# A change to a kernel

A Trainium2 kernel in Tile. Each change is traced through the code before it is run; then its result is given, and at the end why.

## The inputs

From the reference program:

~~~python
D_MODEL = 1024
BATCH = 1
SEQ = 256
DEPTH = 2
PLE_DIM = 256
N_HEADS = 16
HEAD_DIM = 64
ATT_DIM = N_HEADS * HEAD_DIM
NSA_KV_HEADS = 4
NSA_KV_DIM = NSA_KV_HEADS * HEAD_DIM
CMP_BLOCK = 32
CMP_STRIDE = 16
CMP_HIDDEN = 256
SEL_BLOCK = 64
SEL_TOPN = 16
WINDOW = 512
NSA_Q_BLOCK = 64
NSA_PROJ = ATT_DIM + 6 * NSA_KV_DIM + 3 * N_HEADS
MOBA_KV_HEADS = 4
MOBA_KV_DIM = MOBA_KV_HEADS * HEAD_DIM
MOBA_BLOCK = 256
MOBA_TOPK = 3
MOBA_Q_BLOCK = 16
N_GROUPS = 4
EXPERTS_PER_GROUP = 8
N_EXPERTS = N_GROUPS * EXPERTS_PER_GROUP
TOPK_IN_GROUP = 2
D_EXPERT = 128
NORM_EPS = 1e-6
FORCED_SCORE = 1e9
DEPTH_2 = 1
D_MIX = D_MODEL
D_POOL = D_MIX // 2
D_ATTN = D_MIX - D_POOL
POOL_WINDOWS = (2, 4, 8, 16)
N_POOL_GROUPS = len(POOL_WINDOWS)
POOL_GROUP_DIM = D_POOL // N_POOL_GROUPS
N_HEADS_2 = D_ATTN // HEAD_DIM
DILATION_PAIRS = ((128, 1), (512, 4), (2048, 16))
Q_BLOCK = 128
D_PROJ_IN = D_POOL + 3 * D_ATTN
D_FF = 2816
N_MOD = 9
EPS = 1e-6
_drawn_inputs = setup_inputs
def setup_inputs(seed=0):
    out = dict(first_inputs(seed))
    for name, value in second_inputs(seed + 1).items():
        if name != "x":
            out[name + "_2"] = value
    return out
def setup_inputs(seed=0):
    import zlib
    import numpy as np
    out = dict(_drawn_inputs(seed))
    spreads = {}
    factors = {'ln_ple': 2.721,
     'a_ck_pos': 4.009,
     'k_norm_shared': 3.111,
     'b_q_norm': 2.934,
     'moe_b_expert': 3.181,
     'b_ada_2': 4.014,
     'g_ffn1_2': 8.0,
     'g_mix_2': 6.733,
     'pool_scale_2': 8.0,
     'g_ffn2_2': 8.0}
    for name, (base, spread) in spreads.items():
        noise = np.random.default_rng([zlib.crc32(name.encode()), seed]).standard_normal(out[name].shape)
        drawn = base * np.exp(spread * noise) if base else spread * noise
        out[name] = jnp.asarray(drawn.astype(out[name].dtype))
    for name, factor in factors.items():
        out[name] = (out[name] * factor).astype(out[name].dtype)
    return out
~~~

## The kernel

This version passes the check below. Parts that the changes do not touch are left out, as marked.

~~~python
from contextlib import ExitStack, nullcontext
import numpy as np
import concourse.bass as bass
import concourse.tile as tile
from concourse import mybir
F32 = mybir.dt.float32
F32R = mybir.dt.float32r
BF16 = mybir.dt.bfloat16
I32 = mybir.dt.int32
AF = mybir.ActivationFunctionType
OP = mybir.AluOpType
AX = mybir.AxisListType
P = 128
T = 256
D = 1024
KT = 8
EPS = 1e-6
BIG = 1e30
CAP = 32
K = dict(
    raw=9,
    e=7,
    w4=5,
    load_at=[1, 1],
    over_at=1,
    defer=0,
    kinds='rwwrererrrrwrr',
    mid='e',
    recycle=0,
    aside=4,
    aside_ple=1,
    norm_a=1,
# ... lines 33 to 39 stand in the diff
    sw='svvv',
    hp={'rstd': 30, 'silu': 200, 'qn': 100, 'finish': 300, 'split': 60, 'gain': 200},
    keep=[0, 0],
    xlo='g',
    wlo='v',
    head={'nsa': 0, 'ple': 1, 'moba': 0, 'mixer': 1},
    split_first=1,
    w1_early=1,
# ... lines 48 to 52 left out
class Packed:
    def __init__(self):
        self.at, self.n, self.parts = {}, 0, []
    def add(self, name, a):
        a = np.ascontiguousarray(a, dtype=np.float32).reshape(P, -1)
        self.at[name] = (self.n, a.shape[1])
        self.n += a.shape[1]
        self.parts.append(a)
    def array(self):
        return np.ascontiguousarray(np.concatenate(self.parts, axis=1))
def shape_constants():
# ... lines 64 to 66 left out
    c.add("ident", np.eye(P))
    c.add("first_gain", np.zeros((P, KT)))
# ... lines 69 to 76 left out
    c.add("iota", np.tile(np.arange(256)[None], (P, 1)))
    slopes = (2.0 ** (-8.0 * np.arange(1, 17) / 16)).astype(np.float32)
    c.add("slope", np.tile(slopes[None], (P, 1)))
    half = (np.arange(P) // 64)[:, None]
    inv = (np.float64(0.125) / slopes).astype(np.float32)
    c.add("qsc", inv[2 * np.arange(8)[None] + half])
    slopes2 = (2.0 ** (-np.arange(1.0, 9.0))).astype(np.float32)
    inv2 = (0.125 / slopes2).astype(np.float32)
    c.add("qsc2", inv2[2 * np.arange(4)[None] + half])
    mult = ((dist <= 128).astype(np.float32) + (dist % 4 == 0) + (dist % 16 == 0)) * (dist >= 0)
# ... lines 87 to 115 left out
def lay_out(inp):
    a = {k: np.asarray(v) for k, v in inp.items()}
    c, m, _, _ = shape_constants()
# ... lines 119 to 140 left out
    bias = np.concatenate([a["moe_b_group"], np.full((2, 4), -BIG, np.float32), a["moe_b_expert"]], axis=1)
# ... lines 142 to 171 left out
class Block:
    def __init__(self, ctx, tc, A, out, c_at, m_at, s_at, dbg=None):
        self.tc, self.nc, self.A, self.out = tc, tc.nc, A, out
# ... lines 175 to 179 left out
        self.split_p = pool("split", 4)
# ... lines 181 to 183 left out
        self.st = pool("stat", 2)
# ... lines 185 to 197 left out
    def engine(self, c):
        return dict(v=self.nc.vector, g=self.nc.gpsimd)[c]
# ... lines 200 to 205 left out
    def w4(self, shape, dtype=F32):
        t = self.w4p.tile(shape, dtype, tag="w4", name="w4")
        return t
# ... lines 209 to 211 left out
    def psa(self, shape):
        t = self.pa.tile(shape, F32, tag="a", name="a")
        return t
    def psb(self, shape):
        t = self.pb.tile(shape, F32, tag="b", name="b")
        return t
    def c(self, name, lo=0, hi=None):
        o, n = self.c_at[name]
        return self.consts[:, o + lo:o + (n if hi is None else hi)]
    def s(self, name, lo=0, hi=None):
        o, n = self.s_at[name]
        return self.small[:, o + lo:o + (n if hi is None else hi)]
    def inline(self, ins, line="tail"):
        self.tc.stamp_issue_order_token(ins.ins, line)
        return ins
    def copy(self, out, in_, scale=None):
        self.flip ^= 1
        if scale is not None and self.flip:
            self.nc.scalar.activation(out, in_, AF.Identity, scale=scale)
        elif scale is not None:
            self.nc.vector.tensor_scalar(out, in_, scale, None, op0=OP.mult)
        elif self.flip:
            self.nc.scalar.activation(out, in_, AF.Copy)
        else:
            self.nc.vector.tensor_copy(out, in_)
    def unit(self, name, off, n, parts=1):
        src = self.A[name]
        r = self.raw.tile([P, 2048], F32, tag="raw", name="raw")
        m = n // parts
        for i in range(parts):
# ... lines 242 to 244 left out
    def halves(self, raw, n, k):
        nc = self.nc
        m = n // 2
        for i in range(2):
            hi = self.split_p.tile([P, 1024], F32R, tag="hi", name="hi")
            lo = self.split_p.tile([P, 1024], F32R, tag="lo", name="lo")
            pieces = 2 if self.fine and not i else 1
            for j in range(pieces):
                o = m // pieces
                sl, at = slice(j * o, j * o + o), slice(i * m + j * o, i * m + j * o + o)
                eng = nc.vector if self.aside == 0 or j < pieces - 1 else nc.gpsimd
                with self.ahead_by("split"):
                    nc.scalar.activation(hi[:, sl], raw[:, at], AF.Copy)
                    eng.tensor_tensor(lo[:, sl], raw[:, at], hi[:, sl], op=OP.subtract)
            self.fine = False
            self.aside = max(self.aside - 1, 0)
            yield (i * (k // 2), hi[:, :m].rearrange("p (k n) -> p k n", k=k // 2),
                   lo[:, :m].rearrange("p (k n) -> p k n", k=k // 2))
    def parts(self, hi, lo, src, engine=None):
        self.nc.scalar.activation(hi, src, AF.Copy)
        (engine or self.nc.vector).tensor_tensor(lo, src, hi, op=OP.subtract)
    def mm3(self, out, l, r, start, stop, **kw):
        mm = self.nc.tensor.matmul
        mm(out, l[0], r[0], start=start, stop=False, **kw)
        mm(out, l[0], r[1], start=False, stop=False, **kw)
        mm(out, l[1], r[0], start=False, stop=stop, **kw)
    def rsqrt(self, y, v, n):
        nc = self.nc
# ... lines 273 to 288 stand in the diff
    def square_new(self, ci, t):
        if ci + t == 0:
# ... lines 291 to 297 stand in the diff
            if self.squares is not None:
                ss = self.squares[:, tiles[0]:tiles[0] + n]
            else:
                ss = self.stat([P, n, 2], "ss")
                for half in range(2):
# ... lines 303 to 311 stand in the diff
        for j in range(2):
            for t in range(2):
                self.nc.tensor.transpose(ps[:, j, t * P:(t + 1) * P], src[:, t, (2 * k + j) * P:(2 * k + j + 1) * P],
                                         self.ident)
        return ps
    def gained_T(self, gains, head):
        nc = self.nc
        if not head:
            outs = [(self.e([P, KT, T], F32R), self.e([P, KT, T], F32R)) for _ in gains]
            ps = [self.psb([P, 2, T]) for _ in range(KT // 2)]
            for t in range(2):
                for kk in range(KT):
                    nc.tensor.transpose(ps[kk // 2][:, kk % 2, t * P:(t + 1) * P], self.h[:, t, kk * P:(kk + 1) * P],
                                        self.ident)
            for g, (hi, lo) in zip(gains, outs):
                for kk in range(KT):
                    p = ps[kk // 2][:, kk % 2]
                    self.last = nc.scalar.activation(hi[:, kk], p, AF.Identity, scale=g[:, kk:kk + 1])
                    nc.vector.scalar_tensor_tensor(lo[:, kk], p, g[:, kk:kk + 1], hi[:, kk], op0=OP.mult, op1=OP.subtract)
            return outs
        with self.ahead_by("gain"):
            outs = [(self.e([P, KT, T], F32R), self.e([P, KT, T], F32R)) for _ in gains]
            ps = [[self.psb([P, 4, P]) for _ in range(2)] for _ in range(2)]
            def evacuate(t, g, hi, lo):
                sl = slice(t * P, (t + 1) * P)
                for kk in range(KT):
                    p, by = ps[t][kk // 4][:, kk % 4], g[:, kk:kk + 1]
                    self.last = nc.scalar.activation(hi[:, kk, sl], p, AF.Identity, scale=by)
                    nc.vector.scalar_tensor_tensor(lo[:, kk, sl], p, by, hi[:, kk, sl], op0=OP.mult, op1=OP.subtract)
            for t in range(2):
                for kk in range(KT):
                    nc.tensor.transpose(ps[t][kk // 4][:, kk % 4], self.h[:, t, kk * P:(kk + 1) * P], self.ident)
# ... lines 344 to 348 left out
    def modulated_T(self, gain, shift, fill, head=True):
        nc = self.nc
        hi, lo = self.e([P, KT, T], F32R), self.e([P, KT, T], F32R)
        r = [None, None]
        with self.ahead_by("mod"):
            if head:
                for t in range(2):
                    sl = slice(t * P, (t + 1) * P)
                    r[t] = self.rstd([t])
# ... lines 358 to 361 left out
                    pr = self.psa([P, P])
# ... lines 363 to 373 left out
        for rows, ps in self.copies:
# ... lines 375 to 377 left out
    def dense(self, x, name, widths, put, off=0, K=KT, tail=False, between=(), first=None, after=None, head=False):
        for ci, w in enumerate(widths):
# ... lines 380 to 385 left out
            for u in range(K // 4):
                if first:
                    parts = first.pop(0)
                else:
                    parts = self.halves(self.unit(name, off, 4 * w), 4 * w, 4)
# ... lines 391 to 408 left out
        ps = [self.psb([P, 2, T]) for _ in range(2)]
# ... lines 410 to 423 left out
        sl = slice(ci * 512, ci * 512 + 512)
# ... lines 425 to 475 left out
    def put_k(self, idx, ps, gain):
        nc = self.nc
        for hf, eng in ((0, "s"), (1, "v")):
            sl = slice(64 * hf, 64 * hf + 64)
            dst = self.KB[idx // 4][sl, idx % 4:idx % 4 + 2, hf, :]
# ... lines 481 to 486 left out
    def softmax_T(self, j, kb, QT, slopes, dist, mult, gate):
        nc = self.nc
        with self.ahead_by("soft"):
# ... lines 490 to 520 left out
            pT = self.pp_p.tile([P, 2, 3 * P], F32, tag="pT", name="pT")
# ... lines 522 to 528 left out
    def attend(self, oT, pT, v, start, stop):
        mm = self.nc.tensor.matmul
# ... lines 531 to 534 left out
    def compress(self, two):
# ... lines 536 to 568 left out
        nc.scalar.activation(x2, x2, AF.Tanh, scale=float(np.sqrt(2.0 / np.pi)))
        nc.vector.scalar_tensor_tensor(x2, x2, 1.0, hid, op0=OP.add, op1=OP.mult)
        ps = self.psb([P, 2, P])
# ... lines 572 to 577 left out
        for f in range(2):
            nc.scalar.activation(hk[:, f, :, 0:16], ps[:, f, 0:64].rearrange("p (g n) -> p g n", g=4), AF.Copy,
                                 scale=0.5)
# ... lines 581 to 594 left out
        ss = self.stat([P, 1], "kcs")
        nc.scalar.activation(junk, pk, AF.Square, accum_out=ss)
# ... lines 597 to 602 left out
        ps = self.psb([P, 4, 32])
# ... lines 604 to 608 left out
    def compressed_softmax(self, c, QT, gates, PC):
        nc = self.nc
        pT = self.psb([P, 2, T])
# ... lines 612 to 636 left out
    def nsa(self):
        nc = self.nc
        first = [self.unit("w_a_in", 0, 2048, 2)]
# ... lines 640 to 643 left out
        first = [self.halves(raw, 2048, 4) for raw in first]
# ... lines 645 to 663 left out
        def put_win(ci, t, ps):
# ... lines 665 to 670 left out
            nc.scalar.activation(g, g, AF.Tanh, scale=0.5)
            nc.vector.tensor_scalar(g, g, 0.5, 0.5, op0=OP.mult, op1=OP.add)
        compress = self.compress(two)
        off = self.dense(x, "w_a_in", [512], put_sel, off, after=lambda: next(compress))
        next(compress)
        self.KB = [self.keys() for _ in range(2)]
        self.k_T(0, ks, self.s("a_k_norm1"))
        kw = self.w4([P, 2, 256])
# ... lines 679 to 681 left out
        QT = self.e([P, 8, T])
        aT = None
        def pair(j):
            g = j // 2
            oT = self.psb([P, T])
            for br in range(2):
                pT = self.softmax_T(j, self.KB[br][:, g], QT, self.slopes, self.c("dist"), None,
                                    gates[:, :, 2 * j:2 * j + 2, 1 + br])
                self.attend(oT, pT, lambda t, hh: V[:, br, t, 64 * g:64 * g + 64], br == 0, False)
# ... lines 691 to 694 left out
            self.parts(aT[0][:, j], aT[1][:, j], oT)
        self.ada_start()
        q = [self.w4([P, 2, 512]) for _ in range(2)]
# ... lines 698 to 703 left out
        aT = (self.e([P, KT, T], F32R), self.e([P, KT, T], F32R))
        for j in range(8):
            pair(j)
            if j == K["norm_a"]:
                self.q_norm(q[1])
            if j == K["early_a"]:
                self.q_T(QT, 1, q[1], qg)
                self.compressed_softmax(1, QT, gates, PC)
# ... lines 712 to 717 stand in the diff
        xk, xq = self.gained_T([self.s("kv_norm"), self.s("ln_mix1")], K["head"]["moba"])
        r = self.rstd()
        k = self.w4([P, 2, 256])
        V = self.e([P, 2, 256])
        def put_kv(ci, t, ps):
            self.copy(k[:, t], ps[:, 0:256], r[:, t:t + 1])
            self.copy(V[:, t], ps[:, 256:512], r[:, t:t + 1])
        self.dense(xk, "w_kv", [512], put_kv, head=K["head"]["moba"])
# ... lines 726 to 728 left out
        QT = self.e([P, 8, T])
        off = 0
        q = [self.w4([P, 2, 512]) for _ in range(2)]
# ... lines 732 to 736 left out
        aT = (self.e([P, KT, T], F32R), self.e([P, KT, T], F32R))
        for j in range(8):
            g = j // 2
            oT = self.psb([P, T])
            pT = self.softmax_T(j, self.KB[0][:, g], QT, self.slopes, self.c("dist"), None, None)
            self.attend(oT, pT, lambda t, hh: V[:, t, 64 * g:64 * g + 64], True, True)
            self.parts(aT[0][:, j], aT[1][:, j], oT)
            if j == K["norm_b"]:
                self.q_norm(q[1])
            if j == K["early_b"]:
                self.q_T(QT, 1, q[1], qg)
# ... lines 748 to 756 stand in the diff
            o, n = self.m_at["tri"]
            nc.sync.dma_start(tri, self.A["mixc"][:, o:o + n])
            nc.vector.tensor_copy(self.tri, tri)
            self.eoff = self.cp.tile([P, 32], BF16, name="eoff")
            nc.vector.tensor_scalar(self.eoff, self.c("iota", 0, 32), CAP / P, None, op0=OP.mult)
        bias = self.stat([P, 40], "rb", bufs=1)
        b = self.A["bias"]
        nc.sync.dma_start(bias, bass.AP(tensor=b.tensor, offset=b.offset + 40 * i, ap=[[0, P], [1, 40]]))
        wr = self.s(f"router{i}").rearrange("p (k n) -> p k n", n=40)
        nc.gpsimd.tensor_tensor(wr, wr, self.s(f"ln_ffn{i}")[:, :, None].to_broadcast([P, KT, 40]), op=OP.mult)
        t = dict(bias=bias, wr=wr)
        for name, shape, dt in (("L", [P, 2, 40], F32), ("gm", [P, 2, 8], F32), ("gi", [P, 2, 8], mybir.dt.uint32),
                                ("geq", [P, 2, 4], F32), ("le", [P, 2, 4, 8], F32), ("top", [P, 2, 8], F32),
                                ("ix", [P, 2, 8], mybir.dt.uint32), ("fx", [P, 2, 2], F32), ("OH", [P, 2, 2, 32], F32),
                                ("Mb", [P, 2, 32], BF16), ("sl", [P, 2, 2, 32], F32), ("slot", [P, 2, 2], F32),
                                ("over", [P, 2, 2], F32), ("rr2", [P, 2], F32)):
            t[name] = self.stat(shape, name, dt, bufs=1)
# ... lines 774 to 833 stand in the diff
        nc.vector.reciprocal(w[:, :, 0], den)
        nc.vector.tensor_tensor(w[:, :, 1], w[:, :, 0], ex, op=OP.mult)
        pc = self.psb([P, 32])
        for t in range(2):
            nc.tensor.matmul(pc, self.ones_b, Mb[:, t], start=(t == 0), stop=(t == 1))
        full = self.stat([P, 32], "full", bufs=1)
        nc.vector.tensor_scalar(full, pc, CAP + 0.5, None, op0=OP.is_ge)
        n_full = self.stat([P, 1], "nfull", bufs=1)
        nc.vector.tensor_reduce(n_full, full, axis=AX.X, op=OP.add)
        n_full_i = self.stat([P, 1], "nfulli", I32, bufs=1)
        nc.vector.tensor_copy(n_full_i, n_full)
        first = self.next_full(full)
        return w, full, n_full_i, first
# ... lines 847 to 853 stand in the diff
        ahead, held = {}, []
        pending = [(gq, pp, u) for gq in range(4) for pp in range(2) for u in range(4)]
        def pump(kind):
            if hold:
                held.append(kind)
            elif pending:
                load(*pending.pop(0), dict(r="raw", e="e", w="w4")[kind])
        hold = []
        kept = [] if K["defer"] else [(K["load_at"][0] + (K["load_at"][1] > 1), 0, 0)]
        def load(gq, pp, u, where="raw"):
            at = (4 * (8 * i + 2 * gq + pp) + u) * P * 2048
            if where == "w4":
                src = self.A["moe_gu"]
                wg = []
                for kk in range(2):
                    t = self.w4([P, 4, 256])
                    nc.sync.dma_start(t, bass.AP(tensor=src.tensor, offset=src.offset + at + kk * 1024,
                                                 ap=[[2048, P], [256, 4], [1, 256]]))
                    wg.append(t)
            elif where == "e":
                t = self.e([P, 2, 4, 256])
                src = self.A["moe_gu"]
                nc.sync.dma_start(t, bass.AP(tensor=src.tensor, offset=src.offset + at,
                                             ap=[[2048, P], [1024, 2], [256, 4], [1, 256]]))
                wg = [t[:, kk] for kk in range(2)]
            else:
                t = self.unit("moe_gu", at, 2048).rearrange("p (k x n) -> p k x n", k=2, x=4)
                wg = [t[:, kk] for kk in range(2)]
            ahead[gq, pp, u] = where, wg
# ... lines 883 to 888 stand in the diff
            st[gq] = [G, G1, None, [], None]
        def slots(gq, tiles=(0, 1)):
# ... lines 891 to 900 stand in the diff
            pv = self.psb([P, 2, n])
            for pp in range(2):
                for t in range(2):
                    for c in range(2):
                        nc.tensor.matmul(pv[:, pp], G1[t][:, c, pp * P:(pp + 1) * P], rw[:, t, c], start=(t + c == 0),
                                         stop=(t + c == 2))
                        yield
            sv = self.stat([P, 2, 2], "sv")
            if K["sv"]:
                nc.vector.tensor_reduce(sv, pv.rearrange("p q (h c) -> p q c h", h=2), axis=AX.X, op=OP.add)
            else:
                nc.vector.tensor_copy(sv, pv)
            rr = self.stat([P, 2, 2], "rr")
            nc.vector.tensor_scalar(rr[:, 0], sv[:, :, 0], 0.5, None, op0=OP.mult)
            nc.vector.tensor_tensor(rr[:, 1], sv[:, :, 0], rr[:, 0], op=OP.mult)
            st[gq][4] = sv, rr
            yield
        def gather_tile(gq, k, ps, t):
            G = st[gq][0]
# ... lines 920 to 927 stand in the diff
                self.copy(st[gq][2][:, 2 * k + j], ps[:, j], gain[:, 2 * k + j:2 * k + j + 1])
        def gather(gq, k):
            ps = self.psb([P, 2, 256])
            for t in range(2):
                gather_tile(gq, k, ps, t)
        def gate_up(gq, pp, u, beside=None, bank=None):
            _, _, xg, pgs, _ = st[gq]
            if u == 0:
                pgs.append((bank or self.psa)([P, 2, P]))
            where, wg = ahead.pop((gq, pp, u))
            for kk in range(2):
                k = 2 * u + kk
                for x in range(4):
                    o = pp * P + 32 * x
                    mm = nc.tensor.matmul(pgs[pp][32 * x:32 * x + 32], xg[:, k, o:o + 32], wg[kk][:, x],
                                          start=(k == 0), stop=(k == KT - 1))
                    if gq == 3 and pp:
                        inline(mm)
                    if beside and x % K["svx"] == 0:
                        next(beside, None)
            if where == "raw" and kept and (gq, pp, u) >= kept[0]:
                kept.clear()
            elif where == "raw" or where == "e" and K["recycle"]:
                pump(where[0])
        def weights_down(q8):
            wd = []
            for n in range(2):
                for y in range(2):
                    d = self.split_p.tile([P, 2, 512], F32, tag=("hi", "lo")[y], name="wd")
                    nc.sync.dma_start(d, self.A["moe_dn"][2 * q8 + y, n])
                    wd.append(d)
            return wd
        def finish(gq, pp, wd):
            G, _, _, pgs, (sv, rr) = st[gq]
            with self.ahead_by("finish"):
                pv = self.psb([P, T])
                for t in range(2):
                    nc.tensor.transpose(pv[:, t * P:(t + 1) * P], G[:, t, pp * P:(pp + 1) * P].bitcast(F32), self.ident)
                GT = self.wk.tile([P, T], F32R, tag="GT", name="GT")
                nc.scalar.activation(GT, pv, AF.Copy)
                cw = sv[:, pp, 1:2]
                pg = pgs[pp]
                hb = self.wk.tile([P, P], F32, tag="hb", name="hb", bufs=1)
                nc.scalar.activation(hb, pg[:, 0], AF.Tanh, scale=rr[:, 0, pp:pp + 1])
                nc.vector.scalar_tensor_tensor(hb, hb, 1.0, pg[:, 0], op0=OP.add, op1=OP.mult)
                nc.vector.scalar_tensor_tensor(hb, hb, rr[:, 1, pp:pp + 1], pg[:, 1], op0=OP.mult, op1=OP.mult)
                pt = self.psb([P, P])
                nc.tensor.transpose(pt, hb, self.ident)
# ... lines 976 to 987 left out
        inline = lambda ins: self.inline(ins, f"tail{i}")
        def token_parts(pp):
            G = st[3][0]
# ... lines 991 to 997 left out
        def hidden(gq, pp):
# ... lines 999 to 1006 left out
            with self.ahead_by("finish"):
                pt = self.psb([P, P])
# ... lines 1009 to 1028 left out
        def combine_half(back, n):
            for t in range(2):
# ... lines 1031 to 1034 left out
                inline(self.add_h(n, t, ps))
        def last_group(back, values):
            list(values)
            first_hidden = hidden(3, 0)
            next(first_hidden)
            gate_up(3, 1, 0, None, self.psb)
            gate_up(3, 1, 1)
            hT = next(first_hidden)
# ... lines 1043 to 1045 left out
            GT = [token_parts(pp) for pp in range(2)]
# ... lines 1047 to 1049 left out
            self.gate_first = [list(self.halves(self.unit("w_gate", i * D * D, 2048), 2048, 4))]
            second_hidden = hidden(3, 1)
            next(second_hidden)
            acc = [[self.psa([P, 512]) for _ in range(2)] for _ in range(2)]
            def gathered(pp, n, t):
                for part in range(2):
                    inline(nc.tensor.matmul(acc[t][n], GT[pp][:, t * P:(t + 1) * P], y[pp][part][:, n * 512:(n + 1) * 512],
                                            start=(pp + part == 0), stop=(pp + part == 2)))
            with self.ahead_by("finish"):
                for n in range(2):
                    gathered(0, n, 0)
                hT = next(second_hidden)
                for n in range(2):
                    gathered(0, n, 1)
                y.append(down_products(3, 1, wd[3, 1], hT))
                for t in range(2):
                    for n in range(2):
                        gathered(1, n, t)
                        inline(self.add_h(n, t, acc[t][n]))
        def combine(back):
            with self.ahead_by("combine"):
                for n in range(2):
                    for t in range(2):
                        ps = self.psa([P, 512])
                        for b, (GT, y) in enumerate(back):
                            nc.tensor.matmul(ps, GT[:, t * P:(t + 1) * P], y[:, n * 512:(n + 1) * 512],
                                             start=(b == 0), stop=(b == len(back) - 1))
                        self.add_h(n, t, ps)
        OH, Mb, slot, over, L, gm, top, r = (tab[n] for n in ("OH", "Mb", "slot", "over", "L", "gm", "top", "rr2"))
        def x_hi(half, t):
            sl = slice(half * 512, half * 512 + 512)
# ... lines 1081 to 1087 stand in the diff
                pump(kind)
            for t in range(2):
                x_hi(0, t)
            slots_start(0)
            for g in steps:
                next(g)
        wd = {}
        def load_down(gq, pp):
            wd[gq, pp] = weights_down(8 * i + 2 * gq + pp)
        def step():
            next(steps[0])
        def step_wd():
            step()
            x_hi(1, 0)
            load_down(0, 0)
        none = lambda: None
        between = [start, none, step, none, step_wd]
# ... lines 1105 to 1145 stand in the diff
        for k in range(4):
            gather_tile(0, k, first[k], 1)
# ... lines 1148 to 1153 stand in the diff
            nc.vector.tensor_copy(rw[:, :, :, 0], rb)
            nc.vector.tensor_tensor(rw[:, :, :, 2], rb, rw[:, :, :, 0], op=OP.subtract)
            nc.vector.tensor_copy(rw[:, :, :, 1], w)
            nc.vector.tensor_tensor(rw[:, :, :, 3], w, rw[:, :, :, 1], op=OP.subtract)
        else:
            nc.vector.tensor_copy(rw[:, :, :, 0], r[:, :, None].to_broadcast([P, 2, 2]))
            nc.vector.tensor_copy(rw[:, :, :, 1], w)
        over_n = []
        def point(gq, j):
            if not K["defer"] and [gq, j] == list(K["load_at"]):
                over_n.append(self.overflow_load(i, n_full, first))
        for gq in range(4):
            if K["defer"] and gq == K["over_at"]:
                hold.append(1)
# ... lines 1168 to 1179 left out
            slots(gq + 1)
# ... lines 1181 to 1195 left out
            if gq == K["over_at"]:
                if K["defer"]:
                    over_n.append(self.overflow_load(i, n_full, first, False))
                self.overflow(i, xh, r, w, OH, over, full, over_n[0], first, xT if K["keep"][i] else None)
# ... lines 1200 to 1210 left out
    def next_full(self, full):
        nc = self.nc
        one = self.stat([P, 32], "one", bufs=1)
        f = self.stat([P, 1], "onef", bufs=1)
        ids = self.c("iota", 0, 32)
        nc.vector.scalar_tensor_tensor(one, ids, 1.0, full, op0=OP.add, op1=OP.mult)
        nc.vector.tensor_reduce(f, one, axis=AX.X, op=OP.max)
        nc.vector.tensor_scalar(f, f, -1.0, None, op0=OP.add)
        nc.vector.tensor_scalar(one, ids, f, None, op0=OP.is_equal)
        nc.vector.tensor_tensor(full, full, one, op=OP.subtract)
# ... lines 1221 to 1223 left out
    def overflow_load(self, i, n_full, first, load=True):
# ... lines 1225 to 1230 left out
    def overflow(self, i, xh, r, w, OH, over, full, n, first, xT=None):
        nc = self.nc
        kept = xT is not None
        if not kept:
            xT = self.e([P, KT, T])
            one = self.w4([P, 2, T], F32R)
        with self.tc.If(n > 0):
# ... lines 1238 to 1240 left out
            if not kept:
# ... lines 1242 to 1244 left out
                for k in range(KT // 2):
# ... lines 1246 to 1252 left out
                    for j in range(2):
                        kk = 2 * k + j
# ... lines 1255 to 1258 left out
        with self.tc.If(n > 1):
            with self.tc.For_i(1, n, 1) as _:
                one, ei = self.next_full(full)
                self.whole_load(i, ei)
                self.whole_expert(i, xT, r, w, OH, over, one)
    def whole_load(self, i, ei):
# ... lines 1265 to 1270 left out
        for u in range(4):
            src = self.A["moe_gu"][bass.ds(e4 + 8 * i, 1), u, :, :, bass.ds(e & 3, 1), :]
            nc.sync.dma_start(wg[:, 2 * u:2 * u + 2], src.rearrange("a p k x n -> (a p) k (x n)"))
        for h in range(2):
            src = self.A["moe_dn"][bass.ds(e2 + 16 * i, 1), h, :, bass.ds(e & 1, 1), :]
            nc.sync.dma_start(wd[:, h], src.rearrange("a p x n -> (a p) (x n)"))
    def whole_expert(self, i, xT, r, w, OH, over, one):
        nc = self.nc
        wg, wd = self.whole
        tmp = self.stat([P, 2, 2, 32], "sl", bufs=1)
        nc.vector.tensor_tensor(tmp, OH, one[:, None, None, :].to_broadcast([P, 2, 2, 32]), op=OP.mult)
        mine = self.stat([P, 2, 2], "mine", bufs=1)
        nc.vector.tensor_reduce(mine, tmp, axis=AX.X, op=OP.add)
        nc.vector.tensor_tensor(mine, mine, over, op=OP.mult)
        nc.vector.tensor_tensor(mine, mine, w, op=OP.mult)
        wt = self.stat([P, 2], "wt", bufs=1)
        nc.vector.tensor_reduce(wt, mine, axis=AX.X, op=OP.add)
        pg = self.psb([P, 2, T])
        for m in range(2):
            for k in range(KT):
                nc.tensor.matmul(pg[:, m], wg[:, k, m * P:(m + 1) * P], xT[:, k], start=(k == 0), stop=(k == KT - 1))
        pr = self.psb([P, T])
        for t in range(2):
            nc.tensor.transpose(pr[:, t * P:(t + 1) * P], r[:, t:t + 1].to_broadcast([P, P]), self.ident)
        rb = self.wk.tile([P, T], F32, tag="xn", name="rbo", bufs=4)
        nc.vector.tensor_copy(rb, pr)
        gu = self.w4([P, 2, T])
        nc.vector.tensor_tensor(gu, pg, rb[:, None, :].to_broadcast([P, 2, T]), op=OP.mult)
        hT = self.wk.tile([P, T], F32, tag="xn", name="hTo", bufs=4)
        nc.scalar.activation(hT, gu[:, 0], AF.Tanh, scale=0.5)
        nc.vector.scalar_tensor_tensor(hT, hT, 1.0, gu[:, 0], op0=OP.add, op1=OP.mult)
        nc.vector.scalar_tensor_tensor(hT, hT, 0.5, gu[:, 1], op0=OP.mult, op1=OP.mult)
        for t in range(2):
            for h in range(2):
                sl = slice(h * 512, (h + 1) * 512)
                py = (self.psb if t else self.psa)([P, 512])
                nc.tensor.matmul(py, hT[:, t * P:(t + 1) * P], wd[:, h], start=True, stop=True)
                nc.vector.scalar_tensor_tensor(self.h[:, t, sl], py, wt[:, t:t + 1], self.h[:, t, sl],
                                               op0=OP.mult, op1=OP.add)
    def project_load(self, i):
        src = self.A["w_proj"]
# ... lines 1312 to 1335 stand in the diff
        r = self.rstd()
        rh = self.stat([P, 2], "rh")
        nc.vector.tensor_scalar(rh, r, 0.5, None, op0=OP.mult)
        pp = self.pp
        def put(ci, t, ps):
            sl = slice(ci * 512, (ci + 1) * 512)
            g = self.w4([P, 512])
            nc.scalar.activation(g, ps, AF.Tanh, scale=rh[:, t:t + 1])
            nc.vector.scalar_tensor_tensor(g, g, 1.0, pp[:, t, sl], op0=OP.add, op1=OP.mult)
# ... lines 1345 to 1347 left out
        self.dense(x, "w_gate", [512, 512], put, off=i * D * D, tail=True, head=K["head"]["ple"], first=self.gate_first)
    def ada_start(self):
        nc = self.nc
        sc = self.stat([P, KT], "sc", bufs=1)
        nc.scalar.activation(sc, self.s("c"), AF.Tanh, scale=0.5)
        nc.vector.scalar_tensor_tensor(sc, sc, 1.0, self.s("c"), op0=OP.add, op1=OP.mult)
        self.c32 = self.cp.tile([P, KT, 32], F32, name="c32")
        nc.gpsimd.memset(self.c32, 0.0)
        nc.vector.tensor_scalar(self.c32[:, :, 0], sc, 0.5, None, op0=OP.mult)
        self.mods = self.cp.tile([P, 9, KT], F32, name="mods")
    def ada(self, n, psum, later=False):
        nc = self.nc
        if K["ada_eng"][n] != "p":
            eng = self.engine(K["ada_eng"][n])
            rows = self.w4([P, 512])
            for u in range(2):
                raw = self.unit("w_ada", (2 * n + u) * P * 2048, 2048)
                for c in range(4):
                    w, by = raw[:, c * 512:(c + 1) * 512], self.c32[:, 4 * u + c, 0:1]
                    with self.ahead_by("ada_v"):
                        if u + c:
                            eng.scalar_tensor_tensor(rows, w, by, rows, op0=OP.mult, op1=OP.add)
                        else:
                            eng.tensor_scalar(rows, w, by, None, op0=OP.mult)
            self.waiting.append((n, rows))
            return
        ps = psum([P, 512])
# ... lines 1375 to 1379 left out
        rows = self.w4([P, 512])
        if later:
            self.copies.append((rows, ps))
        else:
            self.copy(rows, ps)
        self.waiting.append((n, rows))
# ... lines 1386 to 1398 left out
    def add_gated(self, i):
        gt = self.w4([P, D])
        for n in range(2):
# ... lines 1402 to 1405 left out
            self.nc.scalar.activation(gt[:, n * 512:(n + 1) * 512], ps.rearrange("p k n -> p (k n)"), AF.Copy,
                                      scale=1.0 if i == 1 else 0.5)
# ... lines 1408 to 1435 left out
        for gi, n in enumerate(FF_GROUPS):
# ... lines 1437 to 1483 left out
    def mixer(self):
        nc = self.nc
        x = self.modulated_T(self.mods[:, 4], self.mods[:, 3], ("mixer", 0), K["head"]["mixer"])
        A = self.A["mixc"]
# ... lines 1488 to 1498 left out
        QT = self.e([P, 4, T])
# ... lines 1500 to 1522 left out
        for j in range(4):
            oT = self.psb([P, T])
            pT = self.softmax_T(j, self.KB[0][:, j], QT, self.slopes2, dm[:, 0:T], dm[:, T:], None)
# ... lines 1526 to 1552 left out
    def run(self):
# ... lines 1554 to 1561 left out
        self.ident = self.c("ident")
        self.ones_b = self.cp.tile([P, P], BF16, name="ones_b")
        nc.vector.memset(self.ones_b, 1.0)
        _, _, self.slopes, self.slopes2 = shape_constants()
# ... lines 1566 to 1583 left out
def build(tc, A, out, c_at, m_at, s_at, dbg=None):
    with ExitStack() as ctx:
        Block(ctx, tc, A, out, c_at, m_at, s_at, dbg).run()
def kernel(**inputs):
# ... lines 1588 to 1591 left out
    A = {k: nc.dram_tensor("in_" + k, v.shape, mybir.dt.from_np(v.dtype), kind="ExternalInput").ap()
# ... lines 1593 to 1598 left out
~~~

## The check

Each version is built for the chip and then run in the instruction-level simulator with its race detector on. The run must end, and the outputs must be finite and agree with the reference within bounds. A version can fail by a data race, a semaphore race, a deadlock, NaN or inf, wrong values, a read of memory that it has not written, or a refusal by the build. The simulator fills memory that was never written with NaN and refuses most reads of bytes that still belong to an earlier tile. Tile gives a tile its slot at its first write; tiles of one tag take their slots in the order in which the code first writes them, while other ready work may be reordered; a deadlock over slots is found when the kernel is built.

## Change 1, to the kernel above

~~~diff
--- before.py
+++ after.py
@@ -33,7 +33,7 @@
     early_a=1,
     norm_b=1,
     early_b=3,
-    proj=3,
+    proj=2,
     fine=1,
     fmod=0,
     ada_eng='pppvpppppppvpppppv',
@@ -273,16 +273,17 @@
         cols = v.shape[-1]
         h = self.stat([P, cols], "nh")
         q = self.stat([P, cols], "nq")
-        nc.vector.tensor_scalar(h, v, -0.5 / n, None, op0=OP.mult)
+        ins = [nc.vector.tensor_scalar(h, v, -0.5 / n, None, op0=OP.mult)]
         guess = 0x5F3759DF + ((n.bit_length() // 2) << 23)
-        nc.vector.tensor_scalar(y.bitcast(I32), v.bitcast(I32), -0.5, float(guess), op0=OP.mult, op1=OP.add)
+        ins.append(nc.vector.tensor_scalar(y.bitcast(I32), v.bitcast(I32), -0.5, float(guess), op0=OP.mult, op1=OP.add))
         for _ in range(3):
             if cols == 1:
-                nc.vector.scalar_tensor_tensor(q, y, h, y, op0=OP.mult, op1=OP.mult)
+                ins.append(nc.vector.scalar_tensor_tensor(q, y, h, y, op0=OP.mult, op1=OP.mult))
             else:
-                nc.vector.tensor_tensor(q, y, y, op=OP.mult)
-                nc.vector.tensor_tensor(q, q, h, op=OP.mult)
-            nc.vector.scalar_tensor_tensor(y, q, 1.5, y, op0=OP.add, op1=OP.mult)
+                ins.append(nc.vector.tensor_tensor(q, y, y, op=OP.mult))
+                ins.append(nc.vector.tensor_tensor(q, q, h, op=OP.mult))
+            ins.append(nc.vector.scalar_tensor_tensor(y, q, 1.5, y, op0=OP.add, op1=OP.mult))
+        return ins
     def square(self, out, t, half):
         junk = self.wk.tile([P, 512], BF16, tag="xn", name="junk", bufs=4)
         self.nc.scalar.activation(junk, self.h[:, t, half * 512:(half + 1) * 512], AF.Square, accum_out=out)
@@ -291,7 +292,7 @@
             self.squares = self.stat([P, 2, 2], "squares", bufs=1)
         with self.ahead_by("rstd"):
             self.square(self.squares[:, t, ci:ci + 1], t, ci)
-    def rstd(self, tiles=(0, 1)):
+    def rstd(self, tiles=(0, 1), line=None):
         nc = self.nc
         n = len(tiles)
         with self.ahead_by("rstd"):
@@ -303,9 +304,12 @@
                     for i, t in enumerate(tiles):
                         self.square(ss[:, i, half:half + 1], t, half)
             v = self.stat([P, n], "ssv")
-            nc.vector.scalar_tensor_tensor(v, ss[:, :, 0], D * EPS, ss[:, :, 1], op0=OP.add, op1=OP.add)
+            first = nc.vector.scalar_tensor_tensor(v, ss[:, :, 0], D * EPS, ss[:, :, 1], op0=OP.add, op1=OP.add)
             r = self.stat([P, n], "rstd")
-            self.rsqrt(r, v, D)
+            steps = self.rsqrt(r, v, D)
+            if line:
+                for ins in [first, *steps]:
+                    self.inline(ins, line)
         return r
     def transposed(self, src, k):
         ps = self.psb([P, 2, T])
@@ -712,6 +716,8 @@
             self.fill("nsa", j)
             if j == K["proj"]:
                 self.project_load(0)
+            if j >= 4:
+                self.project(j - 4)
         self.moe(0, aT, "w_a_out")
     def moba(self):
         nc = self.nc
@@ -748,9 +754,12 @@
             self.fill("moba", j)
             if j == K["proj"]:
                 self.project_load(1)
+            if j >= 4:
+                self.project(j - 4)
         self.moe(1, aT, "w_b_out")
     def route_start(self, i):
         nc = self.nc
+        self.line = f"route{i}"
         if i == 0:
             self.tri = self.cp.tile([P, P], BF16, name="tri")
             tri = self.wk.tile([P, P], F32, tag="xn", name="tri_f", bufs=4)
@@ -774,60 +783,62 @@
         return t
     def route(self, i, xT, t, tab):
         nc = self.nc
+        inline = lambda ins: self.inline(ins, self.line)
         L, gm, gi, eq, le, top, ix, thr, OH, Mb, tmp, slot, over = (
             tab[n][:, t] for n in ("L", "gm", "gi", "geq", "le", "top", "ix", "fx", "OH", "Mb", "sl", "slot", "over"))
         for half in range(2):
             ps = self.psb([P, 4, P])
             for k in range(4):
                 kk = 4 * half + k
-                nc.tensor.transpose(ps[:, k], self.h[:, t, kk * P:(kk + 1) * P], self.ident)
+                inline(nc.tensor.transpose(ps[:, k], self.h[:, t, kk * P:(kk + 1) * P], self.ident))
             dst = xT[:, 4 * half:4 * half + 4, t * P:(t + 1) * P]
             if half:
-                nc.scalar.activation(dst, ps, AF.Copy)
+                inline(nc.scalar.activation(dst, ps, AF.Copy))
             else:
-                nc.vector.tensor_copy(dst, ps)
+                inline(nc.vector.tensor_copy(dst, ps))
                 yield
-        r = self.rstd([t])
+        r = self.rstd([t], self.line)
         yield
         pt = self.psa([P, 40])
         for k in range(KT):
-            nc.tensor.matmul(pt, xT[:, k, t * P:(t + 1) * P], tab["wr"][:, k], start=(k == 0), stop=(k == KT - 1))
-        nc.vector.scalar_tensor_tensor(L, pt, r, tab["bias"], op0=OP.mult, op1=OP.add)
-        nc.vector.max(gm, L[:, 0:8])
-        nc.vector.max_index(gi, gm, L[:, 0:8])
-        nc.vector.tensor_tensor(eq, self.c("iota", 0, 4), gi[:, 0:1].to_broadcast([P, 4]), op=OP.not_equal)
-        nc.vector.scalar_tensor_tensor(le, eq[:, :, None].to_broadcast([P, 4, 8]), -3e38,
-                                       L[:, 8:40].rearrange("p (g e) -> p g e", g=4), op0=OP.mult, op1=OP.add)
+            inline(nc.tensor.matmul(pt, xT[:, k, t * P:(t + 1) * P], tab["wr"][:, k], start=(k == 0), stop=(k == KT - 1)))
+        inline(nc.vector.scalar_tensor_tensor(L, pt, r, tab["bias"], op0=OP.mult, op1=OP.add))
+        inline(nc.vector.max(gm, L[:, 0:8]))
+        inline(nc.vector.max_index(gi, gm, L[:, 0:8]))
+        inline(nc.vector.tensor_tensor(eq, self.c("iota", 0, 4), gi[:, 0:1].to_broadcast([P, 4]), op=OP.not_equal))
+        inline(nc.vector.scalar_tensor_tensor(le, eq[:, :, None].to_broadcast([P, 4, 8]), -3e38,
+                                       L[:, 8:40].rearrange("p (g e) -> p g e", g=4), op0=OP.mult, op1=OP.add))
         lt = le.rearrange("p g e -> p (g e)")
-        nc.vector.max(top, lt)
-        nc.vector.max_index(ix, top, lt)
-        nc.vector.tensor_tensor(OH, self.c("iota", 0, 32)[:, None, :].to_broadcast([P, 2, 32]),
-                                ix[:, 0:2, None].to_broadcast([P, 2, 32]), op=OP.is_equal)
-        nc.vector.tensor_tensor(Mb, OH[:, 0], OH[:, 1], op=OP.add)
-        nc.vector.tensor_scalar(thr, ix[:, 0:2], float(CAP), CAP - 0.5, op0=OP.mult, op1=OP.add)
-        nc.vector.tensor_copy(tab["rr2"][:, t:t + 1], r)
+        inline(nc.vector.max(top, lt))
+        inline(nc.vector.max_index(ix, top, lt))
+        inline(nc.vector.tensor_tensor(OH, self.c("iota", 0, 32)[:, None, :].to_broadcast([P, 2, 32]),
+                                ix[:, 0:2, None].to_broadcast([P, 2, 32]), op=OP.is_equal))
+        inline(nc.vector.tensor_tensor(Mb, OH[:, 0], OH[:, 1], op=OP.add))
+        inline(nc.vector.tensor_scalar(thr, ix[:, 0:2], float(CAP), CAP - 0.5, op0=OP.mult, op1=OP.add))
+        inline(nc.vector.tensor_copy(tab["rr2"][:, t:t + 1], r))
         yield
         pr = self.psb([P, 32])
-        nc.tensor.matmul(pr, self.ones_b, self.eoff, start=True, stop=False)
+        inline(nc.tensor.matmul(pr, self.ones_b, self.eoff, start=True, stop=False))
         if t:
-            nc.tensor.matmul(pr, self.ones_b, tab["Mb"][:, 0], start=False, stop=False)
-        nc.tensor.matmul(pr, self.tri, Mb, start=False, stop=True)
+            inline(nc.tensor.matmul(pr, self.ones_b, tab["Mb"][:, 0], start=False, stop=False))
+        inline(nc.tensor.matmul(pr, self.tri, Mb, start=False, stop=True))
         for c in range(2):
-            nc.vector.tensor_tensor_reduce(out=tmp[:, c], in0=OH[:, c], in1=pr, scale=1.0, scalar=0.0,
-                                           op0=OP.mult, op1=OP.add, accum_out=slot[:, c:c + 1])
-        nc.vector.tensor_tensor(over, slot, thr, op=OP.is_ge)
-        nc.vector.scalar_tensor_tensor(slot, over, 1e6, slot, op0=OP.mult, op1=OP.add)
+            inline(nc.vector.tensor_tensor_reduce(out=tmp[:, c], in0=OH[:, c], in1=pr, scale=1.0, scalar=0.0,
+                                           op0=OP.mult, op1=OP.add, accum_out=slot[:, c:c + 1]))
+        inline(nc.vector.tensor_tensor(over, slot, thr, op=OP.is_ge))
+        inline(nc.vector.scalar_tensor_tensor(slot, over, 1e6, slot, op0=OP.mult, op1=OP.add))
         yield
     def route_rest(self, i, Mb, L, gm, top):
         nc = self.nc
+        inline = lambda ins: self.inline(ins, self.line)
         eg = self.stat([P, 2, 4], "eg", bufs=1)
-        nc.vector.tensor_tensor(eg, L[:, :, 0:4], gm[:, :, 0:1].to_broadcast([P, 2, 4]), op=OP.subtract)
+        inline(nc.vector.tensor_tensor(eg, L[:, :, 0:4], gm[:, :, 0:1].to_broadcast([P, 2, 4]), op=OP.subtract))
         nc.scalar.activation(eg, eg, AF.Exp)
         gw = self.stat([P, 2], "gw", bufs=1)
-        nc.vector.tensor_reduce(gw, eg, axis=AX.X, op=OP.add)
+        inline(nc.vector.tensor_reduce(gw, eg, axis=AX.X, op=OP.add))
         w = self.cp.tile([P, 2, 2], F32, name=f"moe_w{i}")
         ex = self.stat([P, 2], "ex", bufs=1)
-        nc.vector.tensor_tensor(ex, top[:, :, 1], top[:, :, 0], op=OP.subtract)
+        inline(nc.vector.tensor_tensor(ex, top[:, :, 1], top[:, :, 0], op=OP.subtract))
         nc.scalar.activation(ex, ex, AF.Exp)
         den = self.stat([P, 2], "dn", bufs=1)
         nc.vector.scalar_tensor_tensor(den, ex, 1.0, gw, op0=OP.add, op1=OP.mult)
@@ -847,7 +858,6 @@
     def moe(self, i, aT, w_out):
         nc = self.nc
         gain = self.s(f"ln_ffn{i}")
-        embedding = self.project_parts(i)
         xT = self.e([P, KT, T])
         xh = [self.e([P, 2, D], F32R), None]
         tab = self.route_start(i)
@@ -883,6 +893,7 @@
         rw = self.stat([P, 2, 2, 4], "rw", F32R, bufs=1) if K["sv"] else self.stat([P, 2, 2, 2], "rw", bufs=1)
         slg = self.stat([P, 4, 2, 2], "slg", bufs=1)
         st = {}
+        routed = lambda ins: self.inline(ins, self.line)
         def slots_start(gq):
             G = self.pp_p.tile([P, 2, 256], F32R, tag="pT", name="G")
             G1 = [self.pp_p.tile([P, 2, 256], F32R if K["sv"] else F32, tag="p", name="G1") for _ in range(2)]
@@ -891,10 +902,18 @@
             G, G1 = st[gq][:2]
             for t in tiles:
                 at = slg[:, gq, t] if gq else slot[:, t]
-                nc.vector.tensor_scalar(G1[t][:, 0], self.c("iota"), at[:, 0:1], None, op0=OP.is_equal)
-                nc.vector.scalar_tensor_tensor(G[:, t], self.c("iota"), at[:, 1:2], G1[t][:, 0],
-                                               op0=OP.is_equal, op1=OP.add)
-                nc.gpsimd.tensor_tensor(G1[t][:, 1], G[:, t], G1[t][:, 0], op=OP.subtract)
+                mark = (lambda ins: ins) if gq else routed
+                mark(nc.vector.tensor_scalar(G1[t][:, 0], self.c("iota"), at[:, 0:1], None, op0=OP.is_equal))
+                mark(nc.vector.scalar_tensor_tensor(G[:, t], self.c("iota"), at[:, 1:2], G1[t][:, 0],
+                                                    op0=OP.is_equal, op1=OP.add))
+                if gq:
+                    slots_second(gq, t)
+        def slots_second(gq, t):
+            G, G1 = st[gq][:2]
+            eng = nc.gpsimd if gq else nc.vector
+            one = eng.tensor_tensor(G1[t][:, 1], G[:, t], G1[t][:, 0], op=OP.subtract)
+            if not gq:
+                routed(one)
         def slot_values(gq):
             G1 = st[gq][1]
             n = 4 if K["sv"] else 2
@@ -920,8 +939,10 @@
             for j in range(2):
                 sl = slice((2 * k + j) * P, (2 * k + j + 1) * P)
                 for part in range(2):
-                    nc.tensor.matmul(ps[:, j], xh[part][:, t, sl], G[:, t], start=(t + j + part == 0),
-                                     stop=(t + part == 2), skip_group_check=True)
+                    mm = nc.tensor.matmul(ps[:, j], xh[part][:, t, sl], G[:, t], start=(t + j + part == 0),
+                                          stop=(t + part == 2), skip_group_check=True)
+                    if not gq:
+                        routed(mm)
             if t and st[gq][2] is None:
                 st[gq][2] = self.e([P, KT, 256])
             for j in range(2 * t):
@@ -1081,7 +1102,7 @@
             nc.scalar.activation(xh[0][:, t, sl], self.h[:, t, sl], AF.Copy)
         def x_lo(half, t):
             sl = slice(half * 512, half * 512 + 512)
-            self.engine(K["xlo"]).tensor_tensor(xh[1][:, t, sl], self.h[:, t, sl], xh[0][:, t, sl], op=OP.subtract)
+            routed(nc.vector.tensor_tensor(xh[1][:, t, sl], self.h[:, t, sl], xh[0][:, t, sl], op=OP.subtract))
         steps = [self.route(i, xT, t, tab) for t in range(2)]
         def start():
             for kind in K["kinds"]:
@@ -1105,41 +1126,27 @@
         self.dense(aT, w_out, [512, 512], self.add_h, tail=True, between=between)
         self.dump(("h1", "h4")[i], self.h)
         xh[1] = self.e([P, 2, D], F32R)
-        hi, lo = ([self.split_p.tile([P, D], F32R, tag=tag, name=tag) for _ in range(2)] for tag in ("hi", "lo"))
-        def w_parts(n):
-            for k in range(2):
-                sl = slice(n * 512, (n + 1) * 512)
-                self.parts(hi[k][:, sl], lo[k][:, sl], self.w_proj[:, k, sl], self.engine(K["wlo"]))
-        w_parts(0)
-        project = self.project(embedding, hi, lo)
+        next(steps[1])
         next(steps[0])
+        x_hi(1, 1)
+        slots(0, [0])
+        x_lo(0, 0)
         next(steps[1])
-        slots(0, [0])
-        for t, half in ((0, 0), (0, 1), (1, 0)):
-            x_lo(half, t)
-        w_parts(1)
-        next(project)
-        next(steps[1])
-        x_hi(1, 1)
-        x_lo(1, 1)
-        next(project)
         first = []
-        def first_gather(k):
-            first.append(self.psb([P, 2, 256]))
-            gather_tile(0, k, first[k], 0)
-        first_gather(0)
-        first_gather(1)
+        for k in range(4):
+            first.append((self.psb if k < 2 else self.psa)([P, 2, 256]))
+        for half in range(2):
+            if half:
+                x_lo(0, 1)
+            for k in range(2 * half, 2 * half + 2):
+                gather_tile(0, k, first[k], 0)
+        for kind in K["mid"][:1]:
+            pump(kind)
         next(steps[1])
         st[0][2] = self.e([P, KT, 256])
         slots(0, [1])
-        next(project)
-        next(project)
-        for kind in K["mid"][:1]:
-            pump(kind)
-        first_gather(2)
-        first_gather(3)
-        for gq in range(1, 4):
-            nc.vector.tensor_scalar(slg[:, gq], slot, -256.0 * gq, None, op0=OP.add)
+        for half in range(2):
+            x_lo(1, half)
         load_down(0, 1)
         for kind in K["mid"][1:]:
             pump(kind)
@@ -1148,6 +1155,10 @@
             if k:
                 gate_up(0, 0, k - 1)
         gate_up(0, 0, 3)
+        for t in range(2):
+            slots_second(0, t)
+        for gq in range(1, 4):
+            nc.vector.tensor_scalar(slg[:, gq], slot, -256.0 * gq, None, op0=OP.add)
         w, full, n_full, first = self.route_rest(i, Mb, L, gm, top)
         if K["sv"]:
             rb = r[:, :, None].to_broadcast([P, 2, 2])
@@ -1312,24 +1323,17 @@
         self.w_proj = self.e([P, 2, D])
         self.nc.sync.dma_start(self.w_proj, bass.AP(tensor=src.tensor, offset=src.offset + i * P * 2048,
                                                     ap=[[2048, P], [1024, 2], [1, 1024]]))
-    def project_parts(self, i):
-        nc = self.nc
-        x = self.w4([P, 2, 2, T], F32R)
-        f = self.w4([P, 2, T])
-        nc.sync.dma_start(f, self.A["pT"][i].rearrange("k p t -> p k t"))
-        self.parts(x[:, 0], x[:, 1], f)
-        return x
-    def project(self, x, hi, lo):
+        self.pT = self.w4([P, 2, T])
+        self.nc.sync.dma_start(self.pT, self.A["pT"][i].rearrange("k p t -> p k t"))
         self.pp = self.e([P, 2, D])
-        for t in range(2):
-            sl = slice(t * P, (t + 1) * P)
-            for n in range(2):
-                ps = self.psa([P, 512])
-                ns = slice(n * 512, (n + 1) * 512)
-                for k in range(2):
-                    self.mm3(ps, (x[:, 0, k, sl], x[:, 1, k, sl]), (hi[k][:, ns], lo[k][:, ns]), k == 0, k == 1)
-                self.nc.scalar.activation(self.pp[:, t, ns], ps, AF.Copy, scale=0.5)
-                yield
+    def project(self, q):
+        t, n = divmod(q, 2)
+        ns = slice(n * 512, (n + 1) * 512)
+        ps = self.psa([P, 512])
+        for k in range(2):
+            self.nc.tensor.matmul(ps, self.pT[:, k, t * P:(t + 1) * P], self.w_proj[:, k, ns], start=(k == 0),
+                                  stop=(k == 1))
+        self.nc.scalar.activation(self.pp[:, t, ns], ps, AF.Copy, scale=0.5)
     def ple(self, i):
         nc = self.nc
         x, = self.gained_T([self.s(f"ln_ple{i}")], K["head"]["ple"])
~~~

### Trace

1. The hunks in the order of the diff.
 - `proj=3` becomes `proj=2`: `project_load` runs one trip earlier in the `nsa` and `moba` loops.
 - `rsqrt` returns its instructions, and `rstd` takes `line` and stamps them.
 - `nsa` and `moba` call `self.project(j - 4)` for j = 4 to 7, with one `psa` tile each.
 - `route_start` sets `self.line`; `route` and `route_rest` stamp most instructions.
 - `moe` drops `project_parts`, so its two `w4` tiles go.
 - `slots` is split: for gq = 0 the `G1[t][:, 1]` subtraction moves to `slots_second`, on the vector engine.
 - `gather_tile` stamps its matmuls for gq = 0. `x_lo` moves to the vector engine.
 - The part of `moe` after `self.dense` is reordered; the `hi`/`lo` split tiles of the projection go; `first[2]` and `first[3]` move to `psa`.
 - `project_load` also loads `self.pT` (`w4`) and creates `self.pp` (`e`); `project` uses plain fp32 matmuls.

2. Projection. At j = 2 `self.w_proj` and `self.pT` are loaded by DMA. At j = 4, q = 0 gives t = 0, n = 0; at j = 5, q = 1 gives t = 0, n = 1; at j = 7, q = 3 gives t = 1, n = 1. All four quarters of `pp` are thus written, each by `activation(self.pp[:, t, ns], ps, AF.Copy, scale=0.5)`. One bank holds [P, 512] fp32, which is 2 KiB. The k loop starts with `start=(k == 0)` and stops at k = 1. Both operands are fp32 in SBUF, and the output is in PSUM, so the operands are legal. Replacing three split products by an fp32 product gives no reason for lost accuracy.

3. Do the `e` slots still suffice (7)? Entering `moe`: two `aT`, `pp`, `xT`, `xh[0]`, and the two `e` loads among `rwwrererrrrwrr` make 7. After `dense` both `aT` tiles are free; `xh[1]` and the `mid` load take their places. `st[0][2]` is first written in the copies of the second gather tile. By then `xT` has had its last reader, the router matmuls of t = 1, since `keep=[0, 0]`. That gives `pp`, `xh[0]`, two loads, `xh[1]`, the `mid` load and `st[0][2]`: 7. The count closes. For `w4` the long-lived `x` of the old code and its short-lived `f` are gone inside `moe`; `pT` ends at j = 7. The `fill` users of `w4` are partly left out, so nothing is claimed beyond that.

4. Could the stamps make a cycle? The generators are advanced in trace order, and every data dependence seen points forward in that order. In `rstd` the list `[first, *steps]` is also in written order. `self.line` is set in `route_start`, which `moe` calls before it defines or uses `routed`. What exactly the token adds is in the builder; with stamps following trace order no backward edge shows.

5. Generator positions. `start` brings each `route` to its first yield. `step` brings t = 0 to the `rstd` yield; `step_wd` brings it past the routing table. After `dense`: `next(steps[1])` finishes transposes and `rstd` of t = 1; `next(steps[0])` writes `slot[:, 0]`; `slots(0, [0])` reads it. `next(steps[1])` makes `Mb` of t = 1, and the following one writes `slot[:, 1]` before `slots(0, [1])`. These orders hold.

6. PSUM for the first gather: `first[0]`, `first[1]` from `psb`, `first[2]`, `first[3]` from `psa`, each [P, 2, 256] fp32, one bank. The group flag is `start=(t + j + part == 0)`, set only once per bank, so the j = 1 columns find cleared bits and overwrite, as the Trainium skill's page on PSUM states for a bank shared by groups on disjoint columns. That closes for tile 0 and tile 1 alike.

7. The split halves. The definition, unchanged in its signature, is `def x_lo(half, t):` with `sl = slice(half * 512, half * 512 + 512)`, writing `xh[1][:, t, sl]`. What do the new calls write, and when?
 - `x_lo(0, 0)`: half 0, t 0, so `xh[1][:, 0, 0:512]`.
 - In the loop at half = 0 nothing is written; k = 0 and 1 are gathered.
 - At half = 1: `x_lo(0, 1)`, which by the signature is half 0, t 1, so `xh[1][:, 1, 0:512]`.
 - After `slots(0, [1])`: `x_lo(1, 0)` writes `xh[1][:, 0, 512:1024]`, and `x_lo(1, 1)` writes `xh[1][:, 1, 512:1024]`.

8. What do the gathers read? `gather_tile(0, k, first[k], 0)` uses `xh[part][:, t, sl]` with `sl = slice((2 * k + j) * P, ...)` and t = 0. For k = 0, j = 0: columns 0 to 127; for k = 1, j = 1: 384 to 511; both are covered by `x_lo(0, 0)`. For k = 2, j = 0, part = 1: `xh[1][:, 0, 512:640]`. For k = 3, j = 1: 896 to 1023. The only writer of these columns is `x_lo(1, 0)`, which the code reaches after this loop, after `next(steps[1])` and after `slots(0, [1])`.

9. Could another writer cover them? `xh[1] = self.e([P, 2, D], F32R)` is created fresh just after `dense`, so nothing earlier can have written it under that name. The removed code called `x_lo(half, t)` for (0, 0), (0, 1), (1, 0) in (t, half) order, which wrote `x_lo(1, 0)` before the gathers of k = 2 and 3. The new loop calls it with its arguments transposed relative to that. `x_hi` is not affected: `x_hi(1, 0)` runs in `step_wd`, so part 0 is good.

10. Does scheduling rescue it? The dependences are tracked in traced order: the matmul comes before the write, so `x_lo(1, 0)` becomes a write after a read and must follow. The read finds bytes no instruction has written for this tile. The slot is one of the reused `e` slots, most likely one held by `aT` before, so the bytes last belonged to an earlier tile; fresh memory would be NaN. The simulator refuses the first case at the matmul itself.

11. Remaining places. `slots_second` for gq = 0 runs after `gate_up(0, 0, 3)`; for gq > 0 `slots` calls it at once, so `G1[t][:, 1]` is written by both paths. `slg` is filled from `slot` before `slots(gq + 1)`. The vector engine may write F32R SBUF tiles here as GpSimd did. `first` is rebound to a result of `route_rest` only after the gathers have used the list.

12. Weighing. The only fault found is the gather of k = 2 and 3 for tile 0, reading `xh[1][:, 0, 512:1024]` before `x_lo(1, 0)`. It is certain on every schedule and occurs in the first `moe`. A deadlock over slots would come earlier, at the build, but the counts that can be formed fit. The forecast is a read of bytes not written for this tile.

Verdict before the run: it reads memory that it has not written, or goes out of bounds (chance of passing: 4 in 100).

### Result

The version read memory that it had not written, or went out of bounds.

~~~text
RuntimeError: Attempt to read data for sbuf tensor e_2131 (id: 338) accessed memory that's potentially conflicting with
  - e_933 (line 204, 
~~~

## Trying a fix

Steps 7 to 10 found it. `e_2131` (id 338) is likely `xh[1]`, read by the gathers of k = 2, 3; `e_933`, with line 204, is the conflicting tile, and the message is cut there. Both swapped `x_lo` calls need `(half, t)` order; `x_lo(0, 0)` is symmetric.

~~~diff
--- before.py
+++ after.py
@@ -1138,5 +1138,5 @@
         for half in range(2):
             if half:
-                x_lo(0, 1)
+                x_lo(1, 0)
             for k in range(2 * half, 2 * half + 2):
                 gather_tile(0, k, first[k], 0)
@@ -1147,5 +1147,5 @@
         slots(0, [1])
         for half in range(2):
-            x_lo(1, half)
+            x_lo(half, 1)
         load_down(0, 1)
         for kind in K["mid"][1:]:
~~~

Columns 512 to 1023 of tile 0 are now written before k = 2 and 3 read them, and both halves of tile 1 before its gathers. `x_hi` has filled part 0 each time. No tile, slot or bank is added. The remaining risk is a second fault that the first hid: the issue order tokens across left-out lines, or the fp32 projection. The printed lines show none, so a pass is likely. Chance of passing: 88 in 100.

The patched version passed the check.

The pass confirms the order of writers and readers in the simulator; the patched version was not run on a chip. The two swapped lines cure the fault and keep each call's place, the stamps and the fp32 projection, so nothing of the change is given up. Both hunks are needed: with the first alone, no call would write `xh[1][:, 1, 0:512]`, which the gathers of tile 1 read. Neither hunk was run alone. That `e_2131` is `xh[1]` stays likely, since the allocation naming it is left out.

## Why change 1 failed

The rule comes from the check's text: most reads of bytes that still belong to an earlier tile are refused, here the matmul's. `xh[1]` is a new tile after `dense`, so each column needs a writer ahead of its reader in the code. The kernel before the change was protected by running its `x_lo` loop ahead of `first_gather`.

By the code, a chip would be harmed too: the late write must follow the read, so the matmuls would use leftover bytes (not run).

The trace in hindsight. The forecast before the first run was right. Steps 7 to 10 decided it. Step 1 is false in "`route` and `route_rest` stamp most instructions" as regards `route_rest`: only three there are stamped, the vector instructions that write `eg`, `gw` and `ex`; the two `AF.Exp` activations and the instructions from `den` on are not. Step 4 rested on the unprinted effect of the token, and step 10 guessed at `aT` as the former owner, which the message does not settle. That the build gave a program settles the slot doubt of step 12; the patched version's pass clears the stamps and the fp32 projection in the simulator.

To carry over. When a loop that fills a tile piece by piece is interleaved with its readers, write out each call's actual indices against the callee's parameter order, and check that every column a reader takes has its writer earlier in the code.
